# A change to a kernel

A Trainium2 kernel in Tile. Each change is traced through the code before it is run; then its result is given, and at the end why.

## The inputs

From the reference program:

~~~python
D_MODEL = 1024
BATCH = 1
SEQ = 256
DEPTH = 2
POOL_WIDTH = 512
POOL_WINDOWS = (2, 4, 8, 16)
POOL_GROUPS = len(POOL_WINDOWS)
POOL_GROUP_DIM = POOL_WIDTH // POOL_GROUPS
GLA_HEADS = 4
GLA_DK = 64
GLA_DV = 128
GLA_KEY_WIDTH = GLA_HEADS * GLA_DK
GLA_VAL_WIDTH = GLA_HEADS * GLA_DV
GLA_GATE_RANK = 16
GLA_GATE_TAU = 16.0
GLA_CHUNK = 64
MLA_HEADS = 8
MLA_Q_RANK = 384
MLA_KV_RANK = 256
MLA_NOPE = 64
MLA_ROPE = 32
MLA_V = 64
MLA_QK = MLA_NOPE + MLA_ROPE
MLA_VAL_WIDTH = MLA_HEADS * MLA_V
ROPE_BASE = 10000.0
Q_BLOCK = 128
N_BRANCH = 3
D_FF = -(-8 * D_MODEL // (3 * 256)) * 256
EPS = 1e-6
IN_SIZES = (POOL_WIDTH, GLA_KEY_WIDTH, GLA_KEY_WIDTH, GLA_VAL_WIDTH, GLA_VAL_WIDTH, GLA_GATE_RANK,
            MLA_Q_RANK, MLA_KV_RANK, MLA_ROPE, N_BRANCH * D_MODEL)
IN_WIDTH = sum(IN_SIZES)
IN_OFFSETS = tuple(int(v) for v in np.cumsum(IN_SIZES)[:-1])
kernel_name = "hybrid_pool_gla_mla_sandwich"
_drawn_inputs = setup_inputs
def setup_inputs(seed: int = 0) -> dict:
    key = jax.random.key(seed)
    ks = jax.random.split(key, 24)
    f32 = jnp.float32
    def dense(k, shape, fan_in):
        return jax.random.normal(k, shape, f32) * (fan_in ** -0.5)
    def gain(k, shape):
        return 1.0 + 0.02 * jax.random.normal(k, shape, f32)
    x = jax.random.normal(ks[0], (BATCH, SEQ, D_MODEL), f32)
    offsets = jax.random.randint(ks[1], (BATCH, 1), 0, 4096, dtype=jnp.int32)
    positions = offsets + jnp.arange(SEQ, dtype=jnp.int32)[None, :]
    return {
        "x": x,
        "positions": positions,
        "norm_pre_mix": gain(ks[2], (DEPTH, D_MODEL)),
        "norm_post_mix": gain(ks[3], (DEPTH, D_MODEL)),
        "norm_pre_ffn": gain(ks[4], (DEPTH, D_MODEL)),
        "norm_post_ffn": gain(ks[5], (DEPTH, D_MODEL)),
        "w_in": dense(ks[6], (DEPTH, D_MODEL, IN_WIDTH), D_MODEL),
        "w_pool": dense(ks[7], (DEPTH, POOL_GROUPS, POOL_GROUP_DIM, POOL_GROUP_DIM), POOL_GROUP_DIM),
        "pool_scale": gain(ks[8], (DEPTH, POOL_WIDTH)),
        "w_a": dense(ks[9], (DEPTH, POOL_WIDTH, D_MODEL), POOL_WIDTH),
        "w_gla_a2": dense(ks[10], (DEPTH, GLA_GATE_RANK, GLA_KEY_WIDTH), GLA_GATE_RANK),
        "b_gla_a": 0.1 * jax.random.normal(ks[11], (DEPTH, GLA_KEY_WIDTH), f32),
        "gla_norm": gain(ks[12], (DEPTH, GLA_VAL_WIDTH)),
        "w_b": dense(ks[13], (DEPTH, GLA_VAL_WIDTH, D_MODEL), GLA_VAL_WIDTH),
        "mla_q_norm": gain(ks[14], (DEPTH, MLA_Q_RANK)),
        "w_mla_uq": dense(ks[15], (DEPTH, MLA_Q_RANK, MLA_HEADS * MLA_QK), MLA_Q_RANK),
        "mla_kv_norm": gain(ks[16], (DEPTH, MLA_KV_RANK)),
        "w_mla_ukv": dense(ks[17], (DEPTH, MLA_KV_RANK, MLA_HEADS * (MLA_NOPE + MLA_V)), MLA_KV_RANK),
        "w_c": dense(ks[18], (DEPTH, MLA_VAL_WIDTH, D_MODEL), MLA_VAL_WIDTH),
        "w_o": dense(ks[19], (DEPTH, D_MODEL, D_MODEL), D_MODEL),
        "w_ffn_gu": dense(ks[20], (DEPTH, D_MODEL, 2 * D_FF), D_MODEL),
        "w_ffn_down": dense(ks[21], (DEPTH, D_FF, D_MODEL), D_FF),
    }
def setup_inputs(seed=0):
    import zlib
    import numpy as np
    out = dict(_drawn_inputs(seed))
    spreads = {}
    factors = {'norm_post_ffn': 3.187,
     'pool_scale': 10.543,
     'gla_norm': 14.198,
     'mla_q_norm': 8.0,
     'mla_kv_norm': 8.0}
    for name, (base, spread) in spreads.items():
        noise = np.random.default_rng([zlib.crc32(name.encode()), seed]).standard_normal(out[name].shape)
        drawn = base * np.exp(spread * noise) if base else spread * noise
        out[name] = __import__('jax').numpy.asarray(drawn.astype(out[name].dtype))
    for name, factor in factors.items():
        out[name] = (out[name] * factor).astype(out[name].dtype)
    return out
~~~

## The kernel

This version passes the check below. Parts that the changes do not touch are left out, as marked.

~~~python
import math
from contextlib import ExitStack
import numpy as np
import concourse.bass as bass
import concourse.tile as tile
from concourse import mybir
from concourse.masks import make_identity
from concourse._compat import with_exitstack
F32 = mybir.dt.float32
F32R = mybir.dt.float32r
I32 = mybir.dt.int32
BF16 = mybir.dt.bfloat16
AF = mybir.ActivationFunctionType
ALU = mybir.AluOpType
AX = mybir.AxisListType
P = 128
D = 1024
T = 256
NT = T // P
DEPTH = 2
KC = D // P
W_POOL = (2, 4, 8, 16)
GH, GDK, GDV, GR = 4, 64, 128, 16
CH = 64
QR, KVR = 384, 256
MH, NOPE, ROPE, MV = 8, 64, 32, 64
QK = NOPE + ROPE
DFF = 2816
FB = DFF // 256
FK = DFF // P
EPS = 1e-6
TAU = 16.0
C1 = QR + KVR + ROPE + GR
BIG = -3.0e38
NXB = 2
SLIP = (12, 15)
WARM = 16
XAT = [1, 3]
G_U, G_QK, G_V, G_R, G_A, G_C, G_B = 0, 1, 2, 3, 4, 6, 8
def _bits(x, n):
    e = math.frexp(x)[1]
    q = 2.0 ** (e - n)
    return math.floor(x / q) * q
def _parts(x, n, m):
    out = []
    for _ in range(m):
        p = _bits(x, n)
        out.append(p)
        x -= p
    return out
@with_exitstack
def hybrid_trunk(ctx, tc, x_in, xT_in, pos, invf, gcol, gains, small, wc1, wp, wuq, wukv, wabc, wo, wgu, wdn, out):
    nc = tc.nc
    const = ctx.enter_context(tc.tile_pool(name="const", bufs=1))
    act = ctx.enter_context(tc.tile_pool(name="act", bufs=1))
    wpool = ctx.enter_context(tc.tile_pool(name="w", bufs=1))
    stat = ctx.enter_context(tc.tile_pool(name="stat", bufs=2))
    mm = ctx.enter_context(tc.tile_pool(name="mm", bufs=4, space=bass.MemoryType.PSUM))
    sm = ctx.enter_context(tc.tile_pool(name="sm", bufs=4, space=bass.MemoryType.PSUM))
    def order(a, b):
        tc.add_manual_dep(b.ins, a.ins.name, mybir.DependencyInfo(mybir.DependencyClass.NoSync, mybir.DependencyReason.DATA),
                          reason="issue order")
    def bank(name):
        return mm.tile([P, 512], F32, tag="mm", name=name)
    def sbank(name):
        return sm.tile([P, 512], F32, tag="sm", name=name)
    loads = []
    def small_load(behind, out, in_):
        order(behind, nc.sync.dma_start(out=out, in_=in_))
    def unit(src, n, where=None, made=None, parts=1, eng=nc.vector):
        raw = wpool.tile([P, 1024], F32, tag="raw", name="raw", bufs=4)
        cut = [slice(k * n // parts, (k + 1) * n // parts) for k in range(parts)]
        for s in cut:
            loads.append(nc.sync.dma_start(out=raw[:, s], in_=src[:, s]))
        if where is None:
            hi = wpool.tile([P, 1024], F32R, tag="whi", name="whi", bufs=7)
            lo = wpool.tile([P, 1024], F32R, tag="wlo", name="wlo", bufs=7)
        else:
            pool, th, bh, tl, bl = where
            hi = pool.tile([P, 1024], F32R, tag=th, name="vhi", bufs=bh)
            lo = pool.tile([P, 1024], F32R, tag=tl, name="vlo", bufs=bl)
# ... lines 82 to 87 left out
    def mm3(ps, xh, xl, wh, wl, start, stop):
        nc.tensor.matmul(ps, lhsT=xh, rhs=wh, start=start, stop=False)
        nc.tensor.matmul(ps, lhsT=xl, rhs=wh, start=False, stop=False)
        nc.tensor.matmul(ps, lhsT=xh, rhs=wl, start=False, stop=stop)
    def group(src, nu, xT, name, late=0, units=None, where=None, made=None, run=None):
        ps = [bank(f"{name}{t}") for t in range(NT)]
        held = []
        for i in range(nu):
# ... lines 96 to 100 left out
            if i < nu - late:
                i, hi, lo = held.pop()
                for j in range(2):
                    kc = 2 * i + j
                    for t in range(NT):
                        xh, xl = xT(t, kc)
                        s = slice(512 * j, 512 * j + 512)
                        mm3(ps[t], xh, xl, hi[:, s], lo[:, s], kc == 0, kc == 2 * nu - 1)
        turns = [(t, q) for t in range(NT) for q in range(0, len(held), 2)]
        for t, q in turns:
            todo = [(2 * i + j, hi[:, 512 * j:512 * j + 512], lo[:, 512 * j:512 * j + 512])
                    for i, hi, lo in held[q:q + 2] for j in range(2)]
            for kc, wh, wl in todo:
                xh, _ = xT(t, kc)
                nc.tensor.matmul(ps[t], lhsT=xh, rhs=wh, start=kc == 0, stop=False)
                i = nc.tensor.matmul(ps[t], lhsT=xh, rhs=wl, start=False, stop=False)
                if run is not None and t == 0:
                    run.append(i)
            for kc, wh, wl in todo:
                _, xl = xT(t, kc)
                i = nc.tensor.matmul(ps[t], lhsT=xl, rhs=wh, start=False, stop=kc == 2 * nu - 1)
                if run is not None and t == 0:
                    run.append(i)
        return ps
    def slip_in(run, fed):
        for f, at in zip(fed, SLIP):
            order(f[1], run[at])
    def group_t(src, nu, xT, name):
        ps = [bank(f"{name}{b}") for b in range(2)]
        for i in range(nu):
            hi, lo = unit(src(i), 1024)
            for j in range(2):
                kc = 2 * i + j
                xh, xl = xT(kc)
                for c in range(4):
                    o = ps[c // 2][:, (c % 2) * T:(c % 2 + 1) * T]
                    s = slice(512 * j + c * P, 512 * j + (c + 1) * P)
                    for n, (a, b) in enumerate(((hi, xh), (lo, xh), (hi, xl))):
                        nc.tensor.matmul(o, lhsT=a[:, s], rhs=b, start=kc == 0 and c % 2 == 0 and n == 0,
                                         stop=kc == 2 * nu - 1 and c % 2 == 1 and n == 2, skip_group_check=True)
        return ps
    ident = const.tile([P, P], F32, name="ident")
    make_identity(nc, ident)
    warm = act.tile([P, 512], BF16, tag="junk", name="warm", bufs=1)
    nc.vector.memset(warm, 0.0)
    table = const.tile([P, 1], F32, name="table")
    nc.scalar.copy(out=table, in_=warm[:, :1])
    wps = sbank("warm")
    def warm_up(n):
        for _ in range(n):
            nc.tensor.matmul(wps[:, :T], lhsT=warm[:, :P], rhs=warm[:, :T], start=True, stop=True)
    warm_up(WARM)
    x = [act.tile([P, D], F32, tag=f"x{t}", name=f"x{t}") for t in range(NT)]
    gc0 = const.tile([P, KC], F32, name="gc0")
    half = const.tile([P, 8], F32, name="half")
    nc.gpsimd.memset(half, -0.5)
    causal = const.tile([P, 2 * P], F32, name="causal")
    nc.gpsimd.memset(causal, 0.0)
    nc.gpsimd.affine_select(out=causal[:, P:], in_=causal[:, P:], pattern=[[-1, P]], compare_op=ALU.is_ge,
                            fill=BIG, base=0, channel_multiplier=1)
    keep = const.tile([P, P], F32, name="keep")
    nc.gpsimd.memset(keep, 1.0)
    nc.gpsimd.affine_select(out=keep, in_=keep, pattern=[[1, P]], compare_op=ALU.is_ge,
                            fill=0.0, base=0, channel_multiplier=-1)
    nc.gpsimd.affine_select(out=keep[:, CH:], in_=keep[:, CH:], pattern=[[0, P - CH]], compare_op=ALU.is_ge,
                            fill=0.0, base=-CH, channel_multiplier=1)
    ones = const.tile([P, P], F32, name="ones")
    nc.gpsimd.memset(ones, 1.0)
    rcnt = const.tile([P, 4, 16], F32, name="rcnt")
    for g, w in enumerate(W_POOL):
        for t in range(16):
            if t < w - 1 or t == 0:
                nc.gpsimd.memset(rcnt[:, g, t:t + 1], 1.0 / (t + 1))
        nc.gpsimd.memset(rcnt[:, g, w - 1:], 1.0 / w)
    def pow_half(out_, in_, n):
        nc.gpsimd.tensor_tensor(out=out_, in0=in_, in1=half[:, :n], op=ALU.pow)
    def evac_split(hi, lo, src, scale=None):
        if scale is None:
            a = nc.scalar.copy(out=hi, in_=src)
            b = nc.vector.tensor_sub(out=lo, in0=src, in1=hi.bitcast(F32))
        else:
            a = nc.scalar.mul(out=hi, in_=src, mul=scale)
            b = nc.vector.scalar_tensor_tensor(out=lo, in0=src, scalar=scale, in1=hi.bitcast(F32),
                                               op0=ALU.mult, op1=ALU.subtract)
        return a, b
    def feed(src, hi, lo, t, h, scale=None):
        ps = sbank("tp")
        for j in range(4):
            tp = nc.tensor.transpose(out=ps[:, j * P:(j + 1) * P], in_=src[:, j * P:(j + 1) * P], identity=ident)
        o = (slice(None), slice(4 * h, 4 * h + 4), slice(t * P, (t + 1) * P))
        p3 = ps.rearrange("p (a b) -> p a b", a=4)
        hi_op, lo_op = evac_split(hi[o], lo[o], p3, scale)
        return p3, tp, hi_op, lo_op
    def new_hT():
        return (act.tile([P, KC, T], F32R, tag="hTh", name="hTh"), act.tile([P, KC, T], F32R, tag="hTl", name="hTl"))
    def token_scale(t, behind=None):
        st = stat.tile([P, 4], F32, tag="st", name="pst", bufs=2)
        junk = act.tile([P, 512], BF16, tag="junk", name="junk", bufs=1)
        for h in range(2):
            sq = nc.scalar.activation(out=junk, in_=x[t][:, 512 * h:512 * h + 512], func=AF.Square, scale=1.0 / 32.0,
                                      accum_out=st[:, h:h + 1])
            if behind is not None:
                order(behind, sq)
        nc.vector.tensor_scalar(out=st[:, 2:3], in0=st[:, 0:1], scalar1=st[:, 1:2], scalar2=EPS, op0=ALU.add, op1=ALU.add)
        r = stat.tile([P, 2], F32, tag=f"rs{t}", name=f"rs{t}", bufs=2)
        pow_half(r[:, 0:1], st[:, 2:3], 1)
        nc.vector.tensor_scalar(out=r[:, 1:2], in0=r[:, 0:1], scalar1=0.5, scalar2=None, op0=ALU.mult)
        return r
    def across(R, t, r):
        ps = sbank("R")
        nc.tensor.transpose(out=ps[:, :P], in_=r[:, 0:1].to_broadcast([P, P]), identity=ident)
        nc.vector.tensor_copy(out=R[:, t * P:(t + 1) * P], in_=ps[:, :P])
    def square_sum(st, h, ps):
        junk = act.tile([P, 512], BF16, tag="junk", name="junk2", bufs=1)
        return nc.scalar.activation(out=junk, in_=ps, func=AF.Square, scale=1.0 / 32.0, accum_out=st[:, h:h + 1])
    def boundary(ps, gpost, gnext, hT, after=None):
        def gained(t, h):
            o = act.tile([P, 512], F32, tag="xg", name="og", bufs=3)
            return o, nc.vector.tensor_mul(out=o, in0=ps[h][t], in1=gpost[:, 512 * h:512 * h + 512])
        sts, ogs, sqs, fed = [], [], [], []
        for t in range(NT):
            st = stat.tile([P, 4], F32, tag="qst", name="qst", bufs=2)
            square_sum(st, 0, ps[0][t])
            sts.append(st)
            ogs.append([gained(t, 0)[0]])
        for t in range(NT):
            st = sts[t]
            with tc.high_priority():
# ... lines 229 to 236 left out
                for h in range(2):
                    s = slice(512 * h, 512 * h + 512)
                    og = ogs[t][h]
                    n = 256 if gnext is None and h else 512
                    for o in range(0, 512, n):
                        so = slice(512 * h + o, 512 * h + o + n)
                        xn = nc.vector.scalar_tensor_tensor(out=x[t][:, so], in0=og[:, o:o + n], scalar=st[:, 3:4], in1=x[t][:, so],
                                                            op0=ALU.mult, op1=ALU.add)
# ... lines 245 to 256 left out
    def gain_tile(l, k):
        g = act.tile([P, D], F32, tag="gain", name=f"gain{k}", bufs=2)
        small_load(loads[-1], g, gains[l, k * D:(k + 1) * D].partition_broadcast(P))
        return g
    Rm = act.tile([P, T], F32, tag="R", name="Rm", bufs=1)
# ... lines 262 to 264 left out
    def feed_x(i):
        xr = act.tile([P, 2, T], F32, tag="xg", name="xr", bufs=3)
        nc.sync.dma_start(out=xr, in_=xT_in[:, 2 * i:2 * i + 2])
        return [evac_split(hT[0][:, 2 * i + j], hT[1][:, 2 * i + j], xr[:, j], gc0[:, 2 * i + j:2 * i + j + 1]) for j in range(2)]
# ... lines 269 to 276 left out
    cosb = const.tile([P, NT, ROPE // 2], F32, name="cosb")
    sins = const.tile([P, NT, ROPE], F32, name="sins")
    def rope_tables():
        with tc.tile_pool(name="rope", bufs=1) as rp:
            pi_ = rp.tile([P, NT], I32, name="posi")
            small_load(loads[-1], pi_, pos)
            fr = rp.tile([P, 16], F32, name="fr")
            small_load(loads[-1], fr, invf)
            pf = rp.tile([P, NT], F32, name="posf")
            nc.vector.tensor_copy(out=pf, in_=pi_)
            ang = rp.tile([P, NT, 16], F32, name="ang")
# ... lines 288 to 290 left out
            k1 = rp.tile([P, 32], F32, name="k1")
            k2 = rp.tile([P, 32], F32, name="k2")
            magic = 1.5 * 2.0 ** 23
            two_pi = 2.0 * math.pi
            def turns(k, step):
                nc.vector.tensor_scalar(out=k, in0=ang, scalar1=1.0 / step, scalar2=None, op0=ALU.mult)
                nc.vector.tensor_scalar(out=k, in0=k, scalar1=magic, scalar2=None, op0=ALU.add)
                nc.vector.tensor_scalar(out=k, in0=k, scalar1=-magic, scalar2=None, op0=ALU.add)
            def less(k, c):
                nc.vector.scalar_tensor_tensor(out=ang, in0=k, scalar=-c, in1=ang, op0=ALU.mult, op1=ALU.add)
# ... lines 301 to 316 left out
    for l in range(DEPTH):
        with tc.tile_pool(name=f"mix{l}", bufs=1) as mx:
            hh, hl = hT
            def hx(t, kc):
                return hh[:, kc, t * P:(t + 1) * P], hl[:, kc, t * P:(t + 1) * P]
            def hxt(kc):
                return hh[:, kc], hl[:, kc]
            def proj(g, name, late=0, units=None, run=None):
                return group(lambda i: wp[l, g, i], 4, hx, name, late, units, run=run)
# ... lines 326 to 329 left out
            pq = [bank(f"cq{t}") for t in range(NT)]
            pk = [sbank(f"ck{t}") for t in range(NT)]
            for kc in range(KC):
                hi, lo = unit(wc1[l, kc], C1)
# ... lines 334 to 348 left out
            v = mx.tile([P, NT, 512], F32, tag="t4", name="v", bufs=4)
# ... lines 350 to 353 left out
            g_sub = mx.tile([P, QR + KVR + 512], F32, tag="gsub", name="gsub")
            small_load(behind, out=g_sub, in_=gains[l, 4 * D:].partition_broadcast(P))
            g_q, g_kv, g_gla = g_sub[:, :QR], g_sub[:, QR:QR + KVR], g_sub[:, QR + KVR:]
            wsm = mx.tile([P, 776], F32, tag="wsm", name="wsm")
            small_load(behind, out=wsm, in_=small[l])
            with tc.high_priority():
                cc = []
                for t in range(NT):
                    c = mx.tile([P, C1], F32, tag="gm", name=f"cc{t}", bufs=4)
# ... lines 363 to 365 left out
                cTh = mx.tile([P, 5, T], F32R, tag="pa", name="cTh")
                cTl = mx.tile([P, 5, T], F32R, tag="pb", name="cTl")
                krr = []
                for t in range(NT):
                    c = cc[t]
                    st = stat.tile([P, 6], F32, tag="cst", name="cst")
                    junk = act.tile([P, 512], BF16, tag="junk", name="junk3", bufs=1)
# ... lines 373 to 380 left out
                    kr = mx.tile([P, 2, ROPE], F32, tag=f"kr{t}", name=f"kr{t}")
# ... lines 382 to 385 left out
                    for a in range(2):
                        nc.gpsimd.tensor_mul(out=k0[:, a], in0=src[:, a], in1=cosb[:, t])
                        nc.gpsimd.tensor_mul(out=k1_[:, a], in0=src[:, 1 - a], in1=sv[:, a])
                    nc.gpsimd.tensor_add(out=kr[:, 0], in0=kr[:, 0], in1=kr[:, 1])
                    krr.append(kr)
            pu = group_t(lambda i: wp[l, G_U, i], 4, hxt, "u")
            u = [mx.tile([P, 4, 16 + T], F32, tag="t4", name=f"u{i}", bufs=4) for i in range(3)]
            for i in range(3):
                nc.gpsimd.memset(u[i][:, :, :16], 0.0)
            uc = u[0][:, :, 16:]
            for b in range(2):
                nc.vector.tensor_mul(out=uc[:, 2 * b:2 * b + 2], in0=pu[b].rearrange("p (a t) -> p a t", a=2),
                                     in1=Rm[:, None, :].to_broadcast([P, 2, T]))
            for k in range(4):
                src, dst = (u[0], u[1]) if k == 0 else (u[2 - k % 2], u[1 + k % 2])
                d = 1 << k
                nc.vector.tensor_add(out=dst[:, k:, 16:], in0=src[:, k:, 16:], in1=src[:, k:, 16 - d:16 + T - d])
            for g, w in enumerate(W_POOL):
                a = u[1 + g % 2][:, g]
                fix = stat.tile([P, 16], F32, tag="fix", name="fix", bufs=2)
# ... lines 406 to 409 left out
            def gate(g, h, tag, name):
                ps = proj(g + h, f"{name}{h}")
                th = []
                with tc.high_priority():
                    for t in range(NT):
                        o = mx.tile([P, 512], F32, tag=tag, name=f"{name}{t}{h}", bufs=4)
                        nc.scalar.activation(out=o, in_=ps[t], func=AF.Tanh, scale=rh[t])
                        th.append(o)
                return th
            def branch(i, hi, lo, h, name, late=0):
                return group(lambda k: wabc[l, i, h, k], 2,
                             lambda t, kc: (hi[:, kc, t * P:(t + 1) * P], lo[:, kc, t * P:(t + 1) * P]), name, late)
            def merge(o, ps, m):
                with tc.high_priority():
                    nc.vector.scalar_tensor_tensor(out=o, in0=o, scalar=1.0, in1=ps, op0=ALU.add, op1=ALU.mult)
                    if m is not None:
                        nc.vector.tensor_add(out=m, in0=m, in1=o)
            m = [gate(G_A, 0, "gm", "gA")]
            with tc.high_priority():
                for t in range(NT):
                    pt = sbank("cT")
                    for j in range(4):
                        nc.tensor.transpose(out=pt[:, j * P:(j + 1) * P], in_=cc[t][:, j * P:(j + 1) * P], identity=ident)
                    p3 = pt.rearrange("p (a b) -> p a b", a=4)
                    ts_ = slice(t * P, (t + 1) * P)
                    nc.scalar.copy(out=cTh[:, :4, ts_], in_=p3)
                    nc.vector.tensor_sub(out=cTl[:, :4, ts_], in0=p3, in1=cTh[:, :4, ts_].bitcast(F32))
                pt = sbank("cT4")
                for t in range(NT):
                    nc.tensor.transpose(out=pt[:, t * P:(t + 1) * P], in_=cc[t][:, 4 * P:5 * P], identity=ident)
                evac_split(cTh[:, 4], cTl[:, 4], pt[:, :T])
            with tc.high_priority():
                pa1 = sbank("a1T")
                for t in range(NT):
                    nc.tensor.transpose(out=pa1[:GR, t * P:(t + 1) * P], in_=cc[t][:, C1 - GR:C1], identity=ident)
                stk = mx.tile([64 + GR, 2 * T], F32R, tag="g2", name="stk", bufs=5)
                a1s, wa2 = stk[:, :T], stk[:, T:]
                nc.gpsimd.memset(a1s.bitcast(F32), 0.0)
                nc.scalar.copy(out=a1s[:GR], in_=pa1[:GR, :T])
                nc.scalar.copy(out=a1s[32:32 + GR], in_=pa1[:GR, :T])
# ... lines 450 to 454 left out
            with tc.high_priority():
                qT = [mx.tile([QK, 4, T], F32, tag="b4", name=f"qT{g}", bufs=4) for g in range(2)]
                kT = [mx.tile([QK, 4, T], F32, tag="b4", name=f"kT{g}", bufs=4) for g in range(2)]
                def nope(dst, w, k0, nk, name):
                    for g in range(2):
                        ps = sbank(f"{name}{g}")
                        for kc in range(nk):
                            hi, lo = w[kc]
                            for j in range(2):
                                s = slice((2 * g + j) * P, (2 * g + j + 1) * P)
                                o = ps[:, j * T:(j + 1) * T]
                                xh, xl = cTh[:, k0 + kc], cTl[:, k0 + kc]
                                for n, (a, b) in enumerate(((hi, xh), (lo, xh), (hi, xl))):
                                    nc.tensor.matmul(o, lhsT=a[:, s], rhs=b, start=kc == 0 and j == 0 and n == 0,
                                                     stop=kc == nk - 1 and j == 1 and n == 2, skip_group_check=True)
                        p3 = ps.rearrange("p (j t) -> p j t", j=2)
                        d4 = dst[g].rearrange("p (j e) t -> p j e t", e=2)
# ... lines 472 to 474 left out
                qrt = mx.tile([P, NT, 512], F32, tag="t4", name="qrt", bufs=4)
                for t in range(NT):
                    ps = sbank(f"qr{t}")
                    for kc in range(3):
                        hi, lo = uq[kc]
                        ts_ = slice(t * P, (t + 1) * P)
                        mm3(ps[:, :T], cTh[:, kc, ts_], cTl[:, kc, ts_], hi[:, 512:768], lo[:, 512:768], kc == 0, kc == 2)
                    q4 = ps[:, :T].rearrange("p (h a f) -> p h a f", h=MH, a=2)
                    r0 = qrt[:, t]
                    ra = r0[:, :T].rearrange("p (h a f) -> p h a f", h=MH, a=2)
                    rb = r0[:, T:].rearrange("p (h a f) -> p h a f", h=MH, a=2)
                    cb = cosb[:, t:t + 1].to_broadcast([P, MH, 16])
                    for a in range(2):
                        nc.vector.tensor_mul(out=ra[:, :, a], in0=q4[:, :, a], in1=cb)
                        nc.vector.tensor_mul(out=rb[:, :, a], in0=q4[:, :, 1 - a],
                                             in1=sins[:, t:t + 1, 16 * a:16 * a + 16].to_broadcast([P, MH, 16]))
                    nc.gpsimd.tensor_add(out=r0[:, :T], in0=r0[:, :T], in1=r0[:, T:])
                    qr.append(r0)
                nope(qT, uq, 0, 3, "qn")
                nope(kT, ukv, 3, 2, "kn")
                mv = mx.tile([P, NT, 512], F32, tag="t4", name="mv", bufs=4)
                for t in range(NT):
                    ps = sbank(f"mv{t}")
                    for kc in range(2):
                        hi, lo = ukv[kc]
                        ts_ = slice(t * P, (t + 1) * P)
                        mm3(ps, cTh[:, 3 + kc, ts_], cTl[:, 3 + kc, ts_], hi[:, 512:], lo[:, 512:], kc == 0, kc == 1)
                    nc.scalar.copy(out=mv[:, t], in_=ps)
                for g in range(2):
                    ps = sbank(f"qrT{g}")
                    for t in range(NT):
                        nc.tensor.transpose(out=ps[:, t * P:(t + 1) * P], in_=qr[t][:, g * P:(g + 1) * P], identity=ident)
                    if g == 0:
                        for t in range(NT):
                            nc.tensor.transpose(out=ps[:ROPE, T + t * P:T + (t + 1) * P], in_=krr[t][:, 0], identity=ident)
                        krT = mx.tile([QK, T], F32, tag="k1", name="krT")
# ... lines 511 to 513 left out
                    for j in range(4):
                        nc.gpsimd.tensor_copy(out=kT[g][NOPE:, j], in_=krT[NOPE:])
            def yin():
                hi = mx.tile([P, 4, T], F32R, tag="yh", name="yh")
                lo = mx.tile([P, 4, T], F32R, tag="yl", name="yl")
                return hi, lo
            with tc.high_priority():
                ah, al = yin()
                for g2 in range(2):
                    ps = sbank(f"yp{g2}")
                    for j in range(2):
                        g = 2 * g2 + j
                        nc.tensor.matmul(ps[:, j * T:(j + 1) * T], lhsT=wsm[:, g * P:(g + 1) * P], rhs=uc[:, g],
                                         start=True, stop=True)
                    for j in range(2):
                        g = 2 * g2 + j
# ... lines 530 to 532 left out
                        nc.vector.scalar_tensor_tensor(out=al[:, g], in0=src, scalar=sc, in1=ah[:, g].bitcast(F32),
                                                       op0=ALU.mult, op1=ALU.subtract)
            pz = sbank("z")
            for b in range(2):
                nc.tensor.matmul(pz[:, b * T:(b + 1) * T], lhsT=wa2[:, b * P:(b + 1) * P], rhs=a1s,
                                 start=True, stop=True)
            z = mx.tile([P, 512], F32, tag="g2", name="z", bufs=5)
            az = mx.tile([P, 512], F32, tag="g2", name="az", bufs=5)
            cum = mx.tile([P, 512], F32, tag="g2", name="cum", bufs=5)
            for b in range(2):
                s = slice(b * T, (b + 1) * T)
                nc.scalar.activation(out=z[:, s], in_=pz[:, s], func=AF.Identity, bias=wsm[:, 772 + b:773 + b])
            nc.scalar.activation(out=az, in_=z, func=AF.Abs)
# ... lines 546 to 548 left out
            for c in range(8):
                s = slice(c * CH, (c + 1) * CH)
                nc.vector.tensor_tensor_scan(out=cum[:, s], data0=ones[:, :CH], data1=z[:, s], initial=0.0, op0=ALU.mult, op1=ALU.add)
            e1 = mx.tile([P, 512], F32, tag="g2", name="e1", bufs=5)
            e2 = mx.tile([P, 512], F32, tag="g2", name="e2", bufs=5)
            e3 = mx.tile([P, 512], F32, tag="g2", name="e3", bufs=5)
            dec = mx.tile([P, 8], F32, tag="dec", name="dec")
            cum3 = cum.rearrange("p (c s) -> p c s", s=CH)
            nc.scalar.activation(out=e1, in_=cum, func=AF.Exp, scale=1.0 / TAU)
            nc.scalar.activation(out=e2, in_=cum, func=AF.Exp, scale=-1.0 / TAU)
            nc.vector.tensor_sub(out=e3.rearrange("p (c s) -> p c s", s=CH),
                                 in0=cum3[:, :, CH - 1:CH].to_broadcast([P, 8, CH]), in1=cum3)
            nc.scalar.activation(out=e3, in_=e3, func=AF.Exp, scale=1.0 / TAU)
            nc.vector.tensor_copy(out=dec, in_=e1.rearrange("p (c s) -> p c s", s=CH)[:, :, CH - 1])
            m.append(gate(G_A, 1, "gm", "gA"))
            scale = QK ** -0.5
            def attend(g):
                pr = mx.tile([P, 4, 384], F32, tag="pa", name=f"pr{g}")
                st = stat.tile([P, 32], F32, tag="ast", name=f"ast{g}", bufs=2)
                s0 = sbank(f"s0{g}")
                for j in range(4):
                    nc.tensor.matmul(s0[:, j * P:(j + 1) * P], lhsT=qT[g][:, j, :P], rhs=kT[g][:, j, :P], start=True, stop=True)
                for j in range(4):
                    nc.vector.tensor_tensor_reduce(out=pr[:, j, :P], in0=s0[:, j * P:(j + 1) * P], in1=causal[:, P:],
                                                   scale=1.0, scalar=-3.4e38, op0=ALU.add, op1=ALU.max, accum_out=st[:, j:j + 1])
                for jj in range(2):
                    s1 = sbank(f"s1{g}{jj}")
                    for j in range(2):
                        h = 2 * jj + j
                        nc.tensor.matmul(s1[:, j * T:(j + 1) * T], lhsT=qT[g][:, h, P:], rhs=kT[g][:, h], start=True, stop=True)
                    for j in range(2):
                        h = 2 * jj + j
# ... lines 581 to 586 left out
                    nc.scalar.activation(out=s, in_=s, func=AF.Exp, scale=scale, bias=st[:, 8 + k:9 + k],
                                         accum_out=st[:, 16 + k:17 + k])
                nc.vector.reciprocal(out=st[:, 24:32], in_=st[:, 16:24])
                for k in range(8):
                    s = pr[:, k, :P] if k < 4 else pr[:, k - 4, P:]
                    nc.vector.tensor_scalar(out=s, in0=s, scalar1=st[:, 24 + k:25 + k], scalar2=None, op0=ALU.mult)
                pT = mx.tile([P, 4, 384], F32, tag="pb", name=f"pT{g}")
                for b in range(3):
                    ps = sbank(f"pT{g}{b}")
                    for j in range(4):
                        nc.tensor.transpose(out=ps[:, j * P:(j + 1) * P], in_=pr[:, j, b * P:(b + 1) * P], identity=ident)
                    o = pT[:, :, b * P:(b + 1) * P]
                    i_ = ps.rearrange("p (a b) -> p a b", a=4)
                    if b == 1:
                        nc.vector.tensor_copy(out=o, in_=i_)
                    else:
                        nc.scalar.copy(out=o, in_=i_)
                return pT
            def weigh(g, pT, ch, cl):
                for jj in range(2):
                    ps = sbank(f"o{g}{jj}")
                    for e in range(2):
                        j = 2 * jj + e
                        h = 4 * g + j
                        o = ps[MV * e:MV * (e + 1)]
                        nc.tensor.matmul(o[:, :T], lhsT=mv[:, 0, h * MV:(h + 1) * MV], rhs=pT[:, j, :T], start=True, stop=False)
                        nc.tensor.matmul(o[:, P:T], lhsT=mv[:, 1, h * MV:(h + 1) * MV], rhs=pT[:, j, T:], start=False, stop=True)
                    evac_split(ch[:, 2 * g + jj], cl[:, 2 * g + jj], ps[:, :T])
            with tc.high_priority():
                pT0 = attend(0)
            for h in range(2):
                ps = branch(0, ah, al, h, "ya")
                for t in range(NT):
                    merge(m[h][t], ps[t], None)
            with tc.high_priority():
                ch, cl = yin()
                weigh(0, pT0, ch, cl)
                pT1 = attend(1)
                weigh(1, pT1, ch, cl)
            with tc.high_priority():
                for e in (e1, e2, e3):
                    nc.vector.tensor_mul(out=e.rearrange("p (b t) -> p b t", b=2), in0=e.rearrange("p (b t) -> p b t", b=2),
                                         in1=Rm[:, None, :].to_broadcast([P, 2, T]))
            pqT, pkT = group_t(lambda i: wp[l, G_QK, i], 4, hxt, "qk")
            with tc.high_priority():
                nc.vector.scalar_tensor_tensor(out=e1, in0=pqT, scalar=GDK ** -0.5, in1=e1, op0=ALU.mult, op1=ALU.mult)
                nc.vector.tensor_mul(out=e2, in0=pkT, in1=e2)
                nc.vector.tensor_mul(out=e3, in0=pkT, in1=e3)
                qd = e1.rearrange("p (b t) -> p b t", b=2)
                ki = e2.rearrange("p (b t) -> p b t", b=2)
                ke = mx.tile([P, NT, T], F32, tag="b4", name="ke", bufs=4)
                pke = sbank("ke")
                for t in range(NT):
                    for b in range(2):
                        nc.tensor.transpose(out=pke[:, t * T + b * P:t * T + (b + 1) * P], in_=e3[:, b * T + t * P:b * T + (t + 1) * P],
                                            identity=ident)
                nc.scalar.copy(out=ke.rearrange("p t c -> p (t c)"), in_=pke)
                att = mx.tile([P, NT, GH, P], F32, tag="pa", name="att")
                attT = [att[:, t] for t in range(NT)]
                nc.gpsimd.memset(att, 0.0)
                for t in range(NT):
                    ps = [sbank(f"at{t}{e}") for e in range(2)]
                    for b in range(2):
                        for e in range(2):
                            nc.tensor.matmul(ps[e][:, b * P:(b + 1) * P], lhsT=ki[64 * e:64 * e + 64, b, t * P:(t + 1) * P],
                                             rhs=qd[64 * e:64 * e + 64, b, t * P:(t + 1) * P], start=True, stop=True)
                    for b in range(2):
                        for e in range(2):
                            nc.vector.copy_predicated(out=attT[t][:, 2 * b + e], mask=keep.bitcast(I32), data=ps[e][:, b * P:(b + 1) * P])
                St = mx.tile([P, 3, 2, P], F32, tag="b4", name="S", bufs=4)
                S = [St[:, c] for c in range(3)]
                for c in range(3):
                    t, r = c // 2, 64 * (c % 2)
                    ps = sbank(f"kv{c}")
                    for b in range(2):
                        for e in range(2):
                            h = 2 * b + e
                            nc.tensor.matmul(ps[64 * e:64 * e + 64, b * P:(b + 1) * P], lhsT=ke[r:r + 64, t, h * GDK:(h + 1) * GDK],
                                             rhs=v[r:r + 64, t, h * P:(h + 1) * P], start=True, stop=True)
                    for b in range(2):
                        for e in range(2):
                            rows = slice(64 * e, 64 * e + 64)
                            src = ps[rows, b * P:(b + 1) * P]
                            if c == 0:
                                nc.vector.tensor_copy(out=S[0][rows, b], in_=src)
                            else:
                                nc.vector.scalar_tensor_tensor(out=S[c][rows, b], in0=S[c - 1][rows, b],
                                                               scalar=dec[rows, 4 * b + c:4 * b + c + 1], in1=src,
                                                               op0=ALU.mult, op1=ALU.add)
            gc = [gate(G_C, h, "gt", "gC") for h in range(2)]
            for h in range(2):
                ps = branch(2, ch, cl, h, "yc")
                for t in range(NT):
                    merge(gc[h][t], ps[t], m[h][t])
            prr = proj(G_R, "r")
            with tc.high_priority():
                rg = mx.tile([P, NT, 512], F32, tag="t4", name="rg", bufs=4)
                for t in range(NT):
                    nc.scalar.activation(out=rg[:, t], in_=prr[t], func=AF.Tanh, scale=rh[t])
                    nc.vector.scalar_tensor_tensor(out=rg[:, t], in0=rg[:, t], scalar=1.0, in1=prr[t], op0=ALU.add, op1=ALU.mult)
                    nc.vector.scalar_tensor_tensor(out=rg[:, t], in0=rg[:, t], scalar=rh[t], in1=g_gla, op0=ALU.mult, op1=ALU.mult)
                bh, bl = yin()
                for t in range(NT):
                    on = mx.tile([P, 2, 512], F32, tag="b4", name=f"on{t}", bufs=4)
                    st = stat.tile([P, 12], F32, tag="gst", name=f"gst{t}", bufs=2)
                    po = [sbank(f"og{t}{e}") for e in range(2)]
                    for e in range(2):
                        for b in range(2):
                            h = 2 * b + e
                            o = po[e][:, b * P:(b + 1) * P]
                            nc.tensor.matmul(o, lhsT=attT[t][:, h], rhs=v[:, t, h * P:(h + 1) * P], start=b == 0, stop=False,
                                             skip_group_check=True)
                        for b in range(2):
                            for c in (1, 2, 3):
                                if c // 2 != t:
                                    continue
                                r = 64 * (c % 2)
                                nc.tensor.matmul(po[e][r:r + 64, b * P:(b + 1) * P],
                                                 lhsT=qd[64 * e:64 * e + 64, b, c * CH:(c + 1) * CH],
                                                 rhs=S[c - 1][64 * e:64 * e + 64, b], start=False, stop=b == 1 and c % 2 == 1,
                                                 skip_group_check=True)
                        for b in range(2):
                            h = 2 * b + e
                            nc.scalar.activation(out=on[:, 1, h * P:(h + 1) * P], in_=po[e][:, b * P:(b + 1) * P], func=AF.Square,
                                                 accum_out=st[:, h:h + 1])
                    nc.vector.tensor_scalar(out=st[:, 4:8], in0=st[:, 0:4], scalar1=1.0 / GDV, scalar2=EPS, op0=ALU.mult, op1=ALU.add)
                    pow_half(st[:, 8:12], st[:, 4:8], 4)
                    for h in range(GH):
                        nc.vector.scalar_tensor_tensor(out=on[:, 0, h * P:(h + 1) * P], in0=po[h % 2][:, (h // 2) * P:(h // 2 + 1) * P],
                                                       scalar=st[:, 8 + h:9 + h], in1=rg[:, t, h * P:(h + 1) * P],
                                                       op0=ALU.mult, op1=ALU.mult)
                    ps = sbank(f"oT{t}")
                    for j in range(4):
                        nc.tensor.transpose(out=ps[:, j * P:(j + 1) * P], in_=on[:, 0, j * P:(j + 1) * P], identity=ident)
                    o = (slice(None), slice(0, 4), slice(t * P, (t + 1) * P))
                    evac_split(bh[o], bl[o], ps.rearrange("p (a b) -> p a b", a=4))
            gb = [gate(G_B, h, "gt", "gB") for h in range(2)]
            mT = [[mx.tile([P, 4, T], F32R, tag="b4", name=f"mT{p}{h}", bufs=4) for h in range(2)] for p in range(2)]
            for h in range(2):
                ps = branch(1, bh, bl, h, "yb", late=2 * h)
                for t in range(NT):
                    merge(gb[h][t], ps[t], m[h][t])
                    with tc.high_priority():
                        pt = sbank("mt")
                        for j in range(4):
                            nc.tensor.transpose(out=pt[:, j * P:(j + 1) * P], in_=m[h][t][:, j * P:(j + 1) * P], identity=ident)
                        ts_ = slice(t * P, (t + 1) * P)
                        last = evac_split(mT[0][h][:, :, ts_], mT[1][h][:, :, ts_], pt.rearrange("p (a b) -> p a b", a=4), 0.5)
            def mx_(t, kc):
                ts_ = slice(t * P, (t + 1) * P)
                return mT[0][kc // 4][:, kc % 4, ts_], mT[1][kc // 4][:, kc % 4, ts_]
            g_post, g_ff = gain_tile(l, 1), gain_tile(l, 2)
# ... lines 739 to 744 left out
        with tc.tile_pool(name=f"ffn{l}", bufs=1) as fx:
            hT = new_hT()
            rsc = {}
            Rf = act.tile([P, T], F32, tag="R", name="Rf", bufs=1)
            nh = [fx.tile([P, 4, T], F32R, tag="nh", name=f"nh{h}", bufs=4) for h in range(2)]
            nl = [fx.tile([P, 4, T], F32R, tag="nl", name=f"nl{h}", bufs=4) for h in range(2)]
            def normed(t, r, p3):
                rsc[t] = r
                across(Rf, t, r)
                ts_ = slice(t * P, (t + 1) * P)
                for h in range(2):
                    n = fx.tile([P, 4, P], F32, tag="n", name="n", bufs=4)
                    nc.scalar.copy(out=n, in_=p3[h])
                    nc.vector.tensor_mul(out=n, in0=n, in1=Rf[:, None, ts_].to_broadcast([P, 4, P]))
                    evac_split(nh[h][:, :, ts_], nl[h][:, :, ts_], n)
            fed = boundary(po, g_post, g_ff, hT, normed)
            fh = fx.tile([P, FK, T], F32R, tag="fh", name="fh")
            fl = fx.tile([P, FK, T], F32R, tag="fl", name="fl")
            def hx2(t, kc):
                return hT[0][:, kc, t * P:(t + 1) * P], hT[1][:, kc, t * P:(t + 1) * P]
            for b in range(FB):
                s = slice(2 * b, 2 * b + 2)
                if b < NXB:
                    run = []
# ... lines 769 to 771 left out
                    for t in range(NT):
                        sg = fx.tile([P, 512], F32, tag="sg", name="sg", bufs=3)
# ... lines 774 to 777 left out
                        nc.vector.scalar_tensor_tensor(out=sg[:, :T], in0=ps[t][:, T:], scalar=r, in1=sg[:, :T],
                                                       op0=ALU.mult, op1=ALU.mult)
                        pt = sbank("ft")
                        for j in range(2):
                            nc.tensor.transpose(out=pt[:, j * P:(j + 1) * P], in_=sg[:, j * P:(j + 1) * P], identity=ident)
                        o = (slice(None), s, slice(t * P, (t + 1) * P))
                        evac_split(fh[o], fl[o], pt[:, :T].rearrange("p (a b) -> p a b", a=2))
                else:
                    pg, pu = group_t(lambda i: wgu[l, b, i], 4, lambda kc: (nh[kc // 4][:, kc % 4], nl[kc // 4][:, kc % 4]), f"gw{b}")
                    sg = fx.tile([P, 512], F32, tag="sg", name="sg", bufs=3)
# ... lines 788 to 797 left out
            Rm = act.tile([P, T], F32, tag="R", name="Rm", bufs=1)
            def spread(t, r, p3):
                rsc[t] = r
                across(Rm, t, r)
            fed = boundary(pd, g_post, g_next, hT, spread if g_next is not None else None)
def _pairs(w):
    L, K, N = w.shape
    return np.ascontiguousarray(w.reshape(L, K // 256, 2, P, N // 512, 512).transpose(0, 4, 1, 3, 2, 5)).reshape(
        L, N // 512, K // 256, P, 1024)
def _layout(i):
    f = {k: np.asarray(v) for k, v in i.items()}
    L = DEPTH
# ... lines 810 to 847 left out
def kernel(**inputs):
# ... lines 849 to 852 left out
    for name, a in _layout(inputs).items():
        a = np.ascontiguousarray(a)
        arrays[f"in_{name}_dram"] = a
        args.append(nc.dram_tensor(f"in_{name}_dram", a.shape, mybir.dt.from_np(a.dtype), kind="ExternalInput").ap())
    args.append(nc.dram_tensor("out_0_dram", (T, D), F32, kind="ExternalOutput").ap())
    with tile.TileContext(nc, schedule_with_timeline_sim=True) as tc:
        hybrid_trunk(tc, *args)
    r = _run(nc, [arrays], core_ids=[0])
    return np.asarray(r.results[0]["out_0_dram"]).reshape(1, T, D)
~~~

## The check

Each version is built for the chip and then run in the instruction-level simulator with its race detector on. The run must end, and the outputs must be finite and agree with the reference within bounds. A version can fail by a data race, a semaphore race, a deadlock, NaN or inf, wrong values, a read of memory that it has not written, or a refusal by the build. The simulator fills memory that was never written with NaN and refuses most reads of bytes that still belong to an earlier tile. Tile gives a tile its slot at its first write; tiles of one tag take their slots in the order in which the code first writes them, while other ready work may be reordered; a deadlock over slots is found when the kernel is built.

## Change 1, to the kernel above

~~~diff
--- before.py
+++ after.py
@@ -162,8 +162,6 @@
     nc.gpsimd.memset(keep, 1.0)
     nc.gpsimd.affine_select(out=keep, in_=keep, pattern=[[1, P]], compare_op=ALU.is_ge,
                             fill=0.0, base=0, channel_multiplier=-1)
-    nc.gpsimd.affine_select(out=keep[:, CH:], in_=keep[:, CH:], pattern=[[0, P - CH]], compare_op=ALU.is_ge,
-                            fill=0.0, base=-CH, channel_multiplier=1)
     ones = const.tile([P, P], F32, name="ones")
     nc.gpsimd.memset(ones, 1.0)
     rcnt = const.tile([P, 4, 16], F32, name="rcnt")
@@ -644,15 +642,20 @@
                 att = mx.tile([P, NT, GH, P], F32, tag="pa", name="att")
                 attT = [att[:, t] for t in range(NT)]
                 nc.gpsimd.memset(att, 0.0)
-                for t in range(NT):
-                    ps = [sbank(f"at{t}{e}") for e in range(2)]
-                    for b in range(2):
-                        for e in range(2):
-                            nc.tensor.matmul(ps[e][:, b * P:(b + 1) * P], lhsT=ki[64 * e:64 * e + 64, b, t * P:(t + 1) * P],
-                                             rhs=qd[64 * e:64 * e + 64, b, t * P:(t + 1) * P], start=True, stop=True)
-                    for b in range(2):
-                        for e in range(2):
-                            nc.vector.copy_predicated(out=attT[t][:, 2 * b + e], mask=keep.bitcast(I32), data=ps[e][:, b * P:(b + 1) * P])
+                pat = [sbank(f"at{e}")[:, :NT * 2 * CH].rearrange("p (t b s) -> p t b s", t=NT, b=2) for e in range(2)]
+                for t in range(NT):
+                    for e in range(2):
+                        rows = slice(64 * e, 64 * e + 64)
+                        for b in range(2):
+                            for c in range(2):
+                                s = slice(t * P + c * CH, t * P + (c + 1) * CH)
+                                nc.tensor.matmul(pat[e][c * CH:(c + 1) * CH, t, b], lhsT=ki[rows, b, s], rhs=qd[rows, b, s],
+                                                 start=True, stop=True)
+                    for e in range(2):
+                        for c in range(2):
+                            s = slice(c * CH, (c + 1) * CH)
+                            nc.vector.copy_predicated(out=attT[t][s, e::2, s], data=pat[e][s, t],
+                                                      mask=keep[s, None, s].to_broadcast([CH, 2, CH]).bitcast(I32))
                 St = mx.tile([P, 3, 2, P], F32, tag="b4", name="S", bufs=4)
                 S = [St[:, c] for c in range(3)]
                 for c in range(3):
~~~

### Trace

1. The diff, hunk by hunk.
- Hunk 1 removes the second `affine_select` on `keep`, the one over `keep[:, CH:]`. It touches only `keep` ([128, 128] fp32, `const` pool, GpSimd).
- Hunk 2 replaces the per-`t` pair `ps = [sbank(f"at{t}{e}")...]` by one pair `pat[e]` of tag "sm", viewed [128, 2, 2, 64]. Eight 128×128 matmuls become sixteen 64×64 matmuls. The eight `copy_predicated` become eight with 3-D operands, writing `attT[t][s, e::2, s]`. No explicit semaphores are touched.

2. What `keep` holds. `memset(keep, 1.0)` is followed by `pattern=[[1, P]]`, `base=0`, `channel_multiplier=-1`, `is_ge`, `fill=0.0`. The value is col − p, so `keep[p, col]` = 1 where col ≥ p. The removed line used p − 64 ≥ 0 on columns 64..127, which zeroed rows 0..63 × columns 64..127. That block now stays 1. Does anything read it? The only printed reader is `keep[s, None, s]`, with s = 0:64 or 64:128. Both are diagonal blocks. In block c=1, with p = 64+i and col = 64+j, the test is j ≥ i, the same triangle as in block c=0. The removed line left rows 64..127 unchanged, so the diagonal blocks equal those of the old mask. The changed block has no printed reader. Parts of `attend`, `boundary` and others are left out, and `keep` is not named in their printed lines.

3. Waits lost with hunk 1. The removed instruction was a GpSimd write to `keep`. The reader now depends on the first `affine_select`, which Tile tracks as a read after write. `ones` follows with its own memset and depended on nothing removed.

4. Shapes of `pat`. `NT * 2 * CH` = 256 columns, 1 KiB of a 2 KiB bank. The column of (t, b) is t·128 + b·64. Operands: `ki[rows, b, s]` is [64 (K), 64 (M)], `qd[rows, b, s]` is [64 (K), 64 (N)], and the output is [64, 64]. `ki` and `qd` are fp32 SBUF views of `e2` and `e1`, written by the `tensor_mul` and `scalar_tensor_tensor` just above.

5. The matmul loop by hand.
- t=0, e=0, b=0, c=0: s=0:64, rows 0:64, out `pat[0]` partitions 0:64, columns 0:64.
- t=0, e=0, b=0, c=1: s=64:128, out partitions 64:128, columns 0:64.
- t=0, e=1, b=1, c=0: rows 64:128, out `pat[1]` partitions 0:64, columns 64:128.
- t=1, e=1, b=1, c=1 (last): s=192:256, out `pat[1]` partitions 64:128, columns 192:256.

Each bank gets 8 matmuls of 64×64, which tile 128 × 256 exactly once. Token slices end at 256 = T, inside the view. Operand starts are 0 or 64, output starts are 0 or 64. The Trainium skill's page "TensorE: Matmul & The Clock Gate" says the row tile follows the operands' start partition and the column tile follows the output's, at 0/32/64/96. All four combinations (0,0), (0,64), (64,0), (64,64) meet that.

6. Do two row tiles write one bank? The Trainium skill's page "PSUM — Partial Sum Buffer" warns that different row tiles may not access one bank at once, while different column tiles may. Row tile is 64·e, and the bank is `pat[e]`. So e=0 writes only `pat[0]` and e=1 writes only `pat[1]`. The two tiles are live together and hold separate slots of "sm". Inside one bank only the column tile c varies, on disjoint partitions. An earlier holder of the slot is released only after all its accessors, so no older write overlaps. The index `pat[e]` settles this suspicion.

7. Do the start flags destroy data? Every matmul has `start=True, stop=True`. The same PSUM page states that a first matmul clears the written-bits of its bank and quadrants, not the data. Nothing accumulates here. The t=1 matmuls clear bits over columns 0:128, whose values remain and are read only by VectorE. Each element is overwritten by its own starting matmul, so stale contents play no part.

8. TensorE against VectorE on one bank. This is new: t=0's `copy_predicated` reads `pat[e][s, 0]` (columns 0:128), and t=1's matmuls write columns 128:256 of the same bank and quadrants. The addresses are disjoint, but the bank is shared, which would collide if unordered. Both accesses belong to one tile, and Tile's bank tracking serializes a same-bank pair from two engines within a tensor. The order is t=0 matmuls, t=0 copies, t=1 matmuls, t=1 copies. Is there a cycle? The t=0 copies need the t=0 matmuls, the memset of `att` and `keep`; none of these needs a t=1 matmul. The cost is a stall on TensorE, not a hang.

9. Slots of "sm" (bufs=4). The old code took four tiles here; the new code takes two, live across both t. `pat[0]` and `pat[1]` are first written after `pke` and before `kv0`. They are released after the t=1 copies, which wait on nothing allocated later. `kv0..kv2` take the other slots or wait for that release. Slot pressure falls.

10. The copy operands. `attT[t]` is [128, 4, 128]. `attT[t][s, e::2, s]` is [64, 2, 64], heads e and e+2, which is 2b+e for b = 0, 1, as in the old `2 * b + e`. `pat[e][s, t]` is [64, 2 (b), 64]. The mask is [64, 2, 64] with step 0 in the middle dimension; `bitcast(I32)` keeps the 4-byte size and the last dimension has unit step. Out, mask and data all start at partition 64·c, so the SBUF operands share a start quadrant. One input is in PSUM, one mask in SBUF, on VectorE: legal. Trip t=1, e=1, c=1: reads `pat[1]` partitions 64:128, columns 128:256, written by trips (1,1,0,1) and (1,1,1,1); writes heads 1 and 3, rows and columns 64:128. Every PSUM byte read was written under `pat`. Whether the builder takes a zero-step 3-D mask on this instruction, the Trainium skill does not say; the shapes agree and no printed rule is broken.

11. Values. `pat[e][c·64+i, t, b, j]` = Σ over k of key token t·128+c·64+i times query token t·128+c·64+j. That is the diagonal block of the old 128×128 product. It lands at `attT[t][c·64+i, h, c·64+j]` where j ≥ i. Off-diagonal blocks and the lower triangles keep the zeros of `nc.gpsimd.memset(att, 0.0)`, which the copies follow as a write after write. The reader `lhsT=attT[t][:, h]` therefore sees the same matrix. Fewer cross-chunk products are formed, so no new inf arises. Neighbours on VectorE are the `e3` multiply before and the `S[0]` copy after; neither shares a changed buffer.

12. Weighing. No certain fault was found. The possible ones, in order of meeting: a build refusal of the broadcast, bitcast 3-D mask, then a bank conflict. The riskiest new access is the t=1 matmul into `pat[e]` beside t=0's `copy_predicated`. It is closed by the line `pat = [sbank(f"at{e}")...]`, which makes each bank one tile per row tile, so Tile orders the pair. The version is expected to pass.

Verdict before the run: it passes the check (chance of passing: 82 in 100).

### Result

The version passed the check.

## Why change 1 passed

A near version failed with a data race:

~~~text
PsumBankConflict: PSUM bank conflict (core 0): PE WRITE(at_1433) and the earlier PE WRITE(at_1433) both use PSUM bank 6, partitions 0-31, and nothing orders them: the earlier instruction is PE instruction #699 and engine PE is only synchronized with PE instructions through #684. PSUM collision: two Tensor Engine matmuls from different row tiles (stationary operands at SBUF partitions 0 and 64, tiling mode 64x64) write the same PSUM bank quadrant (partitions 0-63 and 0-63) without ordering. The PE array runs different row tiles of one tiling mode concurrently; on trn2 this is NRT error 1004 (PSUM_COLLISION) at 4 or more fp32 columns per matmul and silently wrong sums at 1-2 columns.
[cut]
~~~

From that version to this one:

~~~diff
--- before.py
+++ after.py
@@ -643,18 +643,18 @@
                 attT = [att[:, t] for t in range(NT)]
                 nc.gpsimd.memset(att, 0.0)
-                ps = sbank("at")
-                ps5 = ps.rearrange("p (t h s) -> p t h s", t=NT, h=GH)
-                for t in range(NT):
-                    for h in range(GH):
+                pat = [sbank(f"at{e}")[:, :NT * 2 * CH].rearrange("p (t b s) -> p t b s", t=NT, b=2) for e in range(2)]
+                for t in range(NT):
+                    for e in range(2):
+                        rows = slice(64 * e, 64 * e + 64)
+                        for b in range(2):
+                            for c in range(2):
+                                s = slice(t * P + c * CH, t * P + (c + 1) * CH)
+                                nc.tensor.matmul(pat[e][c * CH:(c + 1) * CH, t, b], lhsT=ki[rows, b, s], rhs=qd[rows, b, s],
+                                                 start=True, stop=True)
+                    for e in range(2):
                         for c in range(2):
-                            b, e = h // 2, h % 2
-                            rows = slice(64 * e, 64 * e + 64)
-                            s = slice(t * P + c * CH, t * P + (c + 1) * CH)
-                            nc.tensor.matmul(ps5[c * CH:(c + 1) * CH, t, h], lhsT=ki[rows, b, s], rhs=qd[rows, b, s],
-                                             start=True, stop=True)
-                    for c in range(2):
-                        s = slice(c * CH, (c + 1) * CH)
-                        nc.vector.copy_predicated(out=attT[t][s, :, s], mask=keep[s, None, s].to_broadcast([CH, GH, CH]).bitcast(I32),
-                                                  data=ps5[s, t])
+                            s = slice(c * CH, (c + 1) * CH)
+                            nc.vector.copy_predicated(out=attT[t][s, e::2, s], data=pat[e][s, t],
+                                                      mask=keep[s, None, s].to_broadcast([CH, 2, CH]).bitcast(I32))
                 St = mx.tile([P, 3, 2, P], F32, tag="b4", name="S", bufs=4)
                 S = [St[:, c] for c in range(3)]
~~~

The change could most easily have broken in where the sixteen 64×64 score matmuls land in PSUM. Their stationary operand `ki[rows, b, s]` starts at partition 0 for e=0 and at 64 for e=1, so there are two row tiles. The deciding rule stands in the message and in the Trainium skill, page "PSUM — Partial Sum Buffer": different row tiles of one tiling mode must not write one bank quadrant unordered. The page adds that different column tiles may share a bank on disjoint partitions.

The line `pat = [sbank(f"at{e}")...]` gives each e its own tile and bank. Within `pat[e]` the output's start partition varies with c, on disjoint partitions, and the row tile stays fixed. The original kernel was protected the same way by `ps = [sbank(f"at{t}{e}") for e in range(2)]`.

The near version had one tile, `ps = sbank("at")`, and wrote `ps5[c * CH:(c + 1) * CH, t, h]` with `b, e = h // 2, h % 2`. Heads h=0 and h=1 then wrote partitions 0-63 of one bank from operands at partitions 0 and 64. That matches the message: two PE writes of `at_1433`, bank 6, tiling mode 64x64. Output partitions 0-63 twice and operands at partitions 0 and 64 make the pair two c=0 matmuls of opposite e; the heads are not named.

The simulator pass settles nothing about the chip (not run).

The trace in hindsight. Step 6 decided it: it tied the row tile 64·e to the bank `pat[e]`, the very hazard the near version hit. Step 12 ranked the TensorE-against-VectorE pair of step 8 as riskiest, whereas the near run points to the row-tile pair of step 6; the line it named closes the row-tile pair, while the pair of step 8 is ordered by Tile's bank tracking within one tile. The result settles step 10's doubt, since the build accepted the zero-step 3-D mask. It also settles step 8 for the checker: no conflict and no hang were reported. Step 2 rested on left-out lines not reading the off-diagonal block of `keep`, and the passing values are consistent with that.

To carry over. When a change packs several small matmuls into fewer PSUM tiles, list each matmul's operand start partition, output bank and output partitions. Matmuls from different row tiles of one tiling mode must not write one bank quadrant unordered: give them separate banks or order them, while column tiles on disjoint partitions may share one.
